# A change to a kernel

A Trainium2 kernel in Tile for eight cores. Each change is traced through the code before it is run; then its result is given, and at the end why.

## The inputs

From the reference program:

~~~python
D_MODEL = 2048
BATCH = 1
SEQ = 256
DEPTH = 1
A_HEADS = 16
A_HEAD_DIM = 128
A_PATTERNS = ((128, 1), (512, 4), (2048, 16))
A_BLOCK = 128
A_WIDTH = A_HEADS * A_HEAD_DIM
B_HEADS = 16
Q_LORA = 512
KV_LORA = 512
QK_NOPE = 128
QK_ROPE = 64
V_HEAD = 128
ROPE_THETA = 10000.0
Q_BLOCK = 128
N_KEYS = 128
N_EXPERTS = N_KEYS * N_KEYS
PEER_HEADS = 8
PEER_QDIM = 256
PEER_TOPK = 16
PEER_CHUNK = 128
LN_EPS = 1e-5
RMS_EPS = 1e-6
ALPHA = (2.0 * DEPTH) ** 0.25
BETA = (8.0 * DEPTH) ** -0.25
NEG = -1e30
IN_SIZES = (A_WIDTH, A_WIDTH, A_WIDTH, Q_LORA, KV_LORA, QK_ROPE, 2 * D_MODEL)
IN_WIDTH = sum(IN_SIZES)
IN_SPLITS = tuple(int(v) for v in np.cumsum(IN_SIZES)[:-1])
kernel_name = 'hybrid_dilated_mla_peer_deepnorm'
~~~

The reference program's inputs, by name, type and shape, before any split over the cores:

~~~text
x: bfloat16 [1, 256, 2048]
w_in: bfloat16 [1, 2048, 11328]
b_gates: bfloat16 [1, 4096]
a_w_out: bfloat16 [1, 2048, 2048]
mla_q_norm: bfloat16 [1, 512]
mla_w_uq: bfloat16 [1, 512, 3072]
mla_kv_norm: bfloat16 [1, 512]
mla_w_ukv: bfloat16 [1, 512, 4096]
mla_w_out: bfloat16 [1, 2048, 2048]
w_out: bfloat16 [1, 2048, 2048]
ln1_g: bfloat16 [1, 2048]
ln1_b: bfloat16 [1, 2048]
peer_w_query: bfloat16 [1, 2048, 2048]
peer_sub_keys_1: bfloat16 [1, 128, 128]
peer_sub_keys_2: bfloat16 [1, 128, 128]
peer_expert_down: bfloat16 [1, 16384, 2048]
peer_expert_up: bfloat16 [1, 16384, 2048]
ln2_g: bfloat16 [1, 2048]
ln2_b: bfloat16 [1, 2048]
~~~

## The kernel

This version passes the check below.

~~~python
import math
import ml_dtypes
import numpy as np
import concourse.bass as bass
import concourse.tile as tile
from concourse import mybir
F32 = mybir.dt.float32
BF = mybir.dt.bfloat16
F16 = mybir.dt.float16
U16 = mybir.dt.uint16
ALU = mybir.AluOpType
AF = mybir.ActivationFunctionType
AX = mybir.AxisListType
GROUPS = [list(range(8))]
ALPHA = 2.0 ** 0.25
KB = 1024
_CORES = ("core_a", "core_b", "hbm")
def input_shard_spec():
    return {
        "a_w_out": (None, None, _CORES),
        "mla_w_uq": (None, None, _CORES),
        "mla_w_ukv": (None, None, _CORES),
        "mla_w_out": (None, None, _CORES),
        "w_out": (None, _CORES, None),
        "peer_w_query": (None, None, _CORES),
        "peer_expert_down": (None, _CORES, None),
        "peer_expert_up": (None, _CORES, None),
    }
def _alibi_tables():
    out = np.zeros((8, 128, 2, 2, 384), dtype=ml_dtypes.bfloat16)
    i = np.arange(256)[:, None]
    j = np.arange(256)[None, :]
    d = i - j
    cnt = ((d >= 0) & (d <= 128)).astype(np.float64)
    cnt += (d >= 0) & (d % 4 == 0)
    cnt += (d >= 0) & (d % 16 == 0)
    for head in range(16):
        slope = 2.0 ** (-8.0 * (head + 1) / 16)
        val = np.where(cnt > 0, -slope * d + np.log(np.maximum(cnt, 0.5)), -1e30)
        hi = val.astype(ml_dtypes.bfloat16)
        lo = np.where(cnt > 0, val - hi.astype(np.float64), 0.0).astype(ml_dtypes.bfloat16)
        for part, m in enumerate((hi, lo)):
            out[head // 2, :, part, head % 2, 0:128] = m[0:128, 0:128]
            out[head // 2, :, part, head % 2, 128:384] = m[128:256, :]
    return out.reshape(8, 128, 1536)
def _rope_table():
    half = 32
    inv = (np.float32(10000.0) ** (-np.arange(half, dtype=np.float32) / half)).astype(np.float32)
    ang = np.arange(256, dtype=np.float32)[:, None] * inv[None, :]
    c = np.cos(ang).T.astype(np.float32)
    s = np.sin(ang).T.astype(np.float32)
    swap = np.zeros((64, 64), np.float32)
    for m in range(64):
        swap[(m + 32) % 64, m] = 1.0
    return np.concatenate(
        [np.concatenate([c, c], 0), np.concatenate([-s, s], 0), swap], 1
    )
def kernel(tc: tile.TileContext, ins: dict, outs: list) -> None:
    nc = tc.nc
    v, sc, te, gp, sy = nc.vector, nc.scalar, nc.tensor, nc.gpsimd, nc.sync
    pid = sy.partition_id()
    pidv = v.partition_id()
    with (
        tc.sbuf_pool(name="arena", bufs=1) as ar,
        tc.sbuf_pool(name="small", bufs=1) as sm,
        tc.sbuf_pool(name="work", bufs=2) as wk,
        tc.psum_pool(name="pmm", bufs=4) as pmm,
        tc.psum_pool(name="plg", bufs=2) as plg,
        tc.psum_pool(name="ptp", bufs=2) as ptp,
    ):
        def at(off, shape, dt, name):
            return ar.tile(shape, dt, name=name, offset=int(off))
        bump = {"p": 36 * KB}
        slots = {}
        def early(shape, dt, name):
            size = int(np.prod(shape[1:])) * mybir.dt.size(dt)
            size = -(-size // 32) * 32
            t = at(bump["p"], shape, dt, name)
            bump["p"] += size
            assert bump["p"] <= 64 * KB, name
            return t
        def early2(shape, dt, name):
            n, offs = slots.setdefault(name, [0, []])
            if n < 2:
                offs.append(bump["p"])
                t = early(shape, dt, f"{name}{n}")
            else:
                t = at(offs[n % 2], shape, dt, f"{name}{n}")
            slots[name][0] += 1
            return t
        def rsqrt(y, x, tmp):
            I32 = mybir.dt.int32
            v.tensor_scalar(tmp.bitcast(I32), x.bitcast(I32), 1, None, op0=ALU.logical_shift_right)
            v.tensor_scalar(y.bitcast(I32), tmp.bitcast(I32), -1.0, 1597463007.0, op0=ALU.mult, op1=ALU.add)
            for _ in range(3):
                v.scalar_tensor_tensor(tmp, y, -0.5, y, op0=ALU.mult, op1=ALU.mult)
                v.tensor_tensor(tmp, tmp, x, op=ALU.mult)
                v.scalar_tensor_tensor(y, tmp, 1.5, y, op0=ALU.add, op1=ALU.mult)
        def mm(name="mm"):
            return pmm.tile([128, 512], F32, name="mm")
        def lg():
            return plg.tile([128, 512], F32, name="lg")
        def xchg(out, in_, **word):
            with tc.collective(replica_groups=GROUPS, shared_outs=[out], sems=1) as cc:
                (s,) = cc.sems
                cc.remote_dma_broadcast_einops(out, in_, remote_sem=s, **word)
                cc.wait_inc(s, 16, acquire=[out])
        class Group:
            def __init__(self, outs):
                self.block = tc.collective(replica_groups=GROUPS, shared_outs=[t[:] for t in outs], sems=len(outs))
                self.cc = self.block.__enter__()
                self.sems = list(self.cc.sems)
            def send(self, out, in_, **word):
                s = self.sems.pop(0)
                self.cc.remote_dma_broadcast_einops(out, in_, remote_sem=s, **word)
                self.cc.wait_inc(s, 16, acquire=[out])
            def close(self):
                self.block.__exit__(None, None, None)
        def load_rows(t, src):
            src = src.rearrange("(k p) c -> p k c", p=128)
            return [lambda k=k: sy.dma_start(out=t[:, k : k + 2], in_=src[:, k : k + 2]) for k in range(0, 16, 2)]
        stack = tc.manual_schedule(
            engines={mybir.EngineType.PE, mybir.EngineType.DVE, mybir.EngineType.Activation, mybir.EngineType.SP}
        )
        stack.__enter__()
        identf = sm.tile([128, 128], F32, name="identf")
        gp.memset(identf[:], 0.0)
        gp.affine_select(
            out=identf[:], in_=identf[:], compare_op=ALU.not_equal, fill=1.0, base=0,
            pattern=[[-1, 128]], channel_multiplier=1,
        )
        identb = sm.tile([128, 128], BF, name="identb")
        identh = sm.tile([128, 128], F16, name="identh")
        onesf = sm.tile([128, 128], F32, name="onesf")
        gp.memset(onesf[:], 1.0 / 2048)
        onesb = sm.tile([128, 2], BF, name="onesb")
        gp.memset(onesb[:], 1.0)
        cmask = sm.tile([128, 128], BF, name="cmask")
        gp.memset(cmask[:], 0.0)
        gp.affine_select(
            out=cmask[:], in_=cmask[:], compare_op=ALU.is_ge, fill=-1e30, base=0,
            pattern=[[-1, 128]], channel_multiplier=1,
        )
        iota16 = sm.tile([128, 16], F16, name="iota16")
        gp.iota(iota16[:], pattern=[[1, 16]], base=0, channel_multiplier=0, allow_small_or_imprecise_dtypes=True)
        xn = at(0, [128, 8, 512], BF, "xn")
        xs = ins["x"][0].rearrange("(c j) (a d) -> a j c d", j=32, a=4)
        for a in range(4):
            (sy if a % 2 == 0 else sc).dma_start(out=xn[32 * a : 32 * a + 32], in_=xs[a])
        w_in = ins["w_in"][0]
        def load_win(t, col, eng=sy):
            src = w_in[:, col].rearrange("(a b j q) c -> a q j b c", a=4, b=8, q=2)
            for a in range(4):
                for q in range(2):
                    eng.dma_start(out=t[32 * a : 32 * a + 32, :, q, :], in_=src[a, q])
        wc = at(96 * KB, [128, 8, 2, 128], BF, "wc")
        load_win(wc[:], bass.ds(pid * 128 + 6144, 128))
        wkr = at(100 * KB, [128, 8, 2, 64], BF, "wkr")
        wqk = [at((102 + 8 * m) * KB, [128, 8, 2, 256], BF, f"wqk{m}") for m in range(2)]
        wv = at(118 * KB, [128, 8, 2, 256], BF, "wv")
        wg = [at((126 + 8 * m) * KB, [128, 8, 2, 256], BF, f"wg{m}") for m in range(2)]
        vrow = sm.tile([4, 128], BF, name="vrow")
        nrow = sm.tile([8, 128], BF, name="nrow")
        gp.dma_start(out=nrow[0:4, :], in_=ins["mla_q_norm"][0].rearrange("(k p) -> k p", k=4))
        gp.dma_start(out=nrow[4:8, :], in_=ins["mla_kv_norm"][0].rearrange("(k p) -> k p", k=4))
        load_win(wkr[:], slice(7168, 7232), gp)
        load_win(wqk[0][:], bass.ds(pid * 256, 256))
        lrow = sm.tile([32, 256], BF, name="lrow")
        for n, nm in enumerate(("ln1_g", "ln1_b", "ln2_g", "ln2_b")):
            sy.dma_start(
                out=lrow[8 * n : 8 * n + 8, :].rearrange("b (a i) -> b a i", a=4),
                in_=ins[nm][0].rearrange("(a b i) -> b a i", a=4, b=8),
            )
        for hf in range(2):
            sy.dma_start(
                out=vrow[2 * hf : 2 + 2 * hf, :],
                in_=ins["b_gates"][0][bass.ds(pid * 256 + 2048 * hf, 256)].rearrange("(m p) -> m p", m=2),
            )
        load_win(wqk[1][:], bass.ds(pid * 256 + 2048, 256))
        load_win(wv[:], bass.ds(pid * 256 + 4096, 256))
        ed = ins["peer_expert_down"][0].rearrange("(e c j) (a d) -> e a j c d", c=4, j=32, a=4)
        EdT, nats = {}, {}
        def load_ed(et):
            nat = at((152, 156, 184, 188, 152, 156, 184, 188, 96, 118, 122, 152, 156, 184, 188, 96)[et] * KB, [128, 4, 512], BF, f"nat{et}")
            for a in range(4):
                sy.dma_start(out=nat[32 * a : 32 * a + 32], in_=ed[et, a])
            nats[et] = nat
        abias = at(149 * KB, [128, 1536], BF, "abias")
        ab_d = nc.inline_tensor(_alibi_tables(), name="c_alibi")
        sy.dma_start(out=abias[:], in_=ab_d[:][bass.ds(pid, 1)].rearrange("o p f -> (o p) f"))
        uq = at(142 * KB, [128, 4, 384], BF, "uq")
        sy.dma_start(out=uq[:], in_=ins["mla_w_uq"][0].rearrange("(k p) c -> p k c", p=128))
        rope_d = nc.inline_tensor(_rope_table(), name="c_rope")
        rope = early([64, 576], F32, "rope")
        sy.dma_start(out=rope[:], in_=rope_d[:])
        ropec, ropes, swp = rope[:, 0:256], rope[:, 256:512], rope[:, 512:576]
        krows = sm.tile([128, 2, 128], BF, name="krows")
        for m in range(2):
            sy.dma_start(out=krows[:, m, :], in_=ins[f"peer_sub_keys_{m + 1}"][0])
        load_ed(0)
        ukv = at(145 * KB, [128, 4, 512], BF, "ukv")
        sy.dma_start(out=ukv[:], in_=ins["mla_w_ukv"][0].rearrange("(k p) c -> p k c", p=128))
        load_win(wg[0][:], bass.ds(pid * 256 + 7232, 256))
        load_ed(1)
        load_win(wg[1][:], bass.ds(pid * 256 + 7232 + 2048, 256))
        awo = at(64 * KB, [128, 16, 256], BF, "awo")
        mwo = at(72 * KB, [128, 16, 256], BF, "mwo")
        wout = at(80 * KB, [128, 2, 2048], BF, "wout")
        wq = at(88 * KB, [128, 8, 2, 256], BF, "wq")
        wq_s = ins["peer_w_query"][0].rearrange("(a b j q) c -> a j b (q c)", a=4, b=8, q=2)
        first = load_rows(awo, ins["a_w_out"][0]) + load_rows(mwo, ins["mla_w_out"][0])
        after = {
            3: [
                lambda k=k, q=q: sy.dma_start(
                    out=wout[:, k, q : q + 512], in_=ins["w_out"][0][128 * k : 128 * k + 128, q : q + 512]
                )
                for q in range(0, 2048, 512)
                for k in range(2)
            ],
            5: [
                lambda a=a, b=b: sy.dma_start(
                    out=wq[32 * a : 32 * a + 32, b : b + 4].rearrange("p b q c -> p b (q c)"), in_=wq_s[a][:, b : b + 4]
                )
                for a in range(4)
                for b in range(0, 8, 4)
            ],
        }
        for f in first:
            f()
        load_ed(2)
        for f in after[3]:
            f()
        load_ed(3)
        chunks = {"n": 0, "limit": 9}
        def blocks(out, lo, src):
            v.transpose(
                out[:].rearrange("p b t q -> p b (t q)").bitcast(F32)[:, :, lo : lo + 32],
                src.bitcast(F32).rearrange("p (b j) -> p b j", j=32),
            )
        def tr_to(n):
            tr(max(0, n - chunks["n"]))
        def tr(n):
            for _ in range(n):
                et, c = divmod(chunks["n"], 4)
                if et >= chunks["limit"]:
                    return
                if c == 0:
                    EdT[et] = at(4 * et * KB, [128, 8, 128, 2], BF, f"EdT{et}")
                blocks(EdT[et], 32 * c, nats[et][:, c, :])
                chunks["n"] += 1
                if c == 3 and et < 4:
                    load_ed(et + 4)
                    for f in after.get(et + 4, ()):
                        f()
                    if et == 3:
                        for n in range(8, 11):
                            load_ed(n)
                elif c == 3 and et < 9:
                    load_ed(et + 7)
        xT = at(160 * KB, [128, 8, 256, 2], BF, "xT")
        for c in range(8):
            blocks(xT, 32 * c, xn[:, c, :])
        v.tensor_copy(identb[:], identf[:])
        vecs = sm.tile([128, 76], F32, name="vecs")
        pst = ptp.tile([128, 1024], BF, name="tp")
        te.transpose(pst[:, 0:8], nrow[:], identb[0:8, 0:8])
        v.tensor_copy(vecs[:, 68:76], pst[:, 0:8])
        gown = sm.tile([128, 1], F32, name="gown")
        v.tensor_copy(gown[:], vecs[:, bass.ds(pidv + 68, 1)])
        bgh = sm.tile([128, 4], F32, name="bgh")
        TILES = [(b, q) for b in range(8) for q in range(2)]
        def proj(out, w, lo, width):
            for n, (b, q) in enumerate(TILES):
                te.matmul(out, w[:, b, q, lo : lo + width], xT[:, b, :, q], start=n == 0, stop=n == 15)
        csend = early([128, 130], F32, "csend")
        ps = mm()
        proj(ps[:, 0:256], wc, 0, 128)
        sc.activation(csend[:, 0:128].bitcast(F16), ps[:, 0:256], AF.Identity, scale=gown[:, 0:1])
        sqc = early([128, 256], BF, "sqc")
        sc.activation(sqc[:], ps[:, 0:256], AF.Square)
        qT = early([128, 2, 256], F16, "qT")
        kT = early([128, 2, 256], F16, "kT")
        vA = early([128, 2, 256], F16, "vA")
        crecv = early([128, 8, 130], F32, "crecv")
        for hh in range(2):
            ps = mm()
            proj(ps[:, 0:256], wqk[0], 128 * hh, 128)
            sc.activation(qT[:, hh, :], ps[:, 0:256], AF.Copy, scale=128.0 ** -0.5)
            if hh == 1:
                ps = lg()
                for t in range(2):
                    te.matmul(
                        ps[:, t : t + 1], sqc[:, 128 * t : 128 * t + 128], onesb[:, 0:1], start=True, stop=True
                    )
                v.tensor_copy(csend[:, 128:130], ps[:, 0:2])
                xchg(crecv[:], csend[:], repeat="R p f -> S p R f")
                v.tensor_copy(identh[:], identf[:])
                sel16f = sm.tile([128, 16], F32, name="sel16f")
                v.tensor_reduce(
                    sel16f[:], identf[:].rearrange("p (r t) -> p t r", t=16), axis=AX.X, op=ALU.add
                )
                sel16 = sm.tile([128, 16], F16, name="sel16")
                v.tensor_copy(sel16[:], sel16f[:])
                tpv = ptp.tile([128, 1024], BF, name="tp")
                te.transpose(tpv[:, 64:68], vrow[:], identb[0:4, 0:4])
                for q in range(2):
                    te.transpose(tpv[:, 32 * q : 32 * q + 32], lrow[:, q::2], identb[0:32, 0:32])
                v.tensor_scalar(bgh[:], tpv[:, 64:68], 0.5, None, op0=ALU.mult)
                v.tensor_copy(
                    vecs[:, 0:64].rearrange("p (n b q) -> p q n b", n=4, q=2),
                    tpv[:, 0:64].rearrange("p (q n b) -> p q n b", q=2, n=4),
                )
                xown = sm.tile([128, 16, 32], F32, name="xown")
                for it in range(2):
                    for q in range(2):
                        v.tensor_scalar(
                            xown[:].rearrange("p (b q) (i t) -> p q i b t", q=2, i=2)[:, q, it],
                            xT[:, :, bass.ds(pidv * 16 + 128 * it, 16), q], ALPHA, None, op0=ALU.mult,
                        )
        for hh in range(2):
            ps = mm()
            proj(ps[:, 0:256], wqk[1], 128 * hh, 128)
            sc.copy(kT[:, hh, :], ps[:, 0:256])
        for t in range(2):
            ps = mm()
            for n, (b, q) in enumerate(TILES):
                te.matmul(
                    ps[:, 0:256], xT[:, b, 128 * t : 128 * t + 128, q], wv[:, b, q, :], start=n == 0, stop=n == 15
                )
            sc.copy(vA[:, t, :], ps[:, 0:256])
        crec = [crecv[:, r, 0:128].bitcast(F16) for r in range(8)]
        ab = abias[:].rearrange("p (s h c) -> p s h c", s=2, h=2)
        asend = [sm.tile([128, 2, 128], F16, name=f"asend{it}") for it in range(2)]
        bsend = [sm.tile([128, 2, 128], F16, name=f"bsend{it}") for it in range(2)]
        qn = early([128, 2, 256], F16, "qn")
        kn = early([128, 2, 256], F16, "kn")
        qr = early([64, 2, 256], F16, "qr")
        krr = early([64, 256], F16, "krr")
        vB = early([128, 2, 256], F16, "vB")
        rms = early([128, 2, 2], F32, "rms")
        rsc = early([128, 2], F32, "rsc")
        units = [(br, hh, it) for it in range(2) for br in "AB" for hh in range(2)]
        state = {}
        def step1(u):
            br, hh, it = units[u]
            L = 128 * (it + 1)
            tk = slice(128 * it, 128 * it + 128)
            ps = lg()
            m = wk.tile([128, 4], F32, name="sm_m")
            if br == "A":
                lo = 0 if it == 0 else 128
                te.matmul(ps[:, 0:L], qT[:, hh, tk], kT[:, hh, 0:L], start=True, stop=False)
                te.matmul(ps[:, 0:L], identb[:], ab[:, 0, hh, lo : lo + L], start=False, stop=False)
                te.matmul(ps[:, 0:L], identb[:], ab[:, 1, hh, lo : lo + L], start=False, stop=True)
                scale = 1.0
            else:
                te.matmul(ps[:, 0:L], qn[:, hh, tk], kn[:, hh, 0:L], start=True, stop=False)
                te.matmul(ps[:, 0:L], qr[:, hh, tk], krr[:, 0:L], start=False, stop=False)
                te.matmul(ps[:, L - 128 : L], identb[:], cmask[:], start=False, stop=True)
                scale = rsc[:, it : it + 1]
            v.reduce_max(m[:, 0:1], ps[:, 0:L], axis=AX.X)
            v.tensor_scalar(m[:, 1:2], m[:, 0:1], scale, -1.0, op0=ALU.mult, op1=ALU.mult)
            e = early2([128, 256], F32, "sm_e")
            sc.activation(e[:, 0:L], ps[:, 0:L], AF.Exp, bias=m[:, 1:2], scale=scale, accum_out=m[:, 2:3])
            state[u] = [m, e]
        def step2(u):
            br, hh, it = units[u]
            L = 128 * (it + 1)
            m, e = state[u]
            v.reciprocal(m[:, 3:4], m[:, 2:3])
            p = early2([128, 256], F16, "sm_p")
            v.tensor_scalar(p[:, 0:L], e[:, 0:L], m[:, 3:4], None, op0=ALU.mult)
            state[u] = p
        def step3(u):
            br, hh, it = units[u]
            L = 128 * (it + 1)
            p = state[u]
            tp = ptp.tile([128, 1024], F16, name="tp")
            for jt in range(it + 1):
                te.transpose(tp[:, 128 * jt : 128 * jt + 128], p[:, 128 * jt : 128 * jt + 128], identh[:])
            pt = early2([128, 256], F16, "sm_pt")
            sc.copy(pt[:, 0:L], tp[:, 0:L])
            state[u] = pt
        def step4(u):
            br, hh, it = units[u]
            pt = state[u]
            vt = vA if br == "A" else vB
            out = (asend if br == "A" else bsend)[it][:, hh, :]
            ps = mm()
            for jt in range(it + 1):
                te.matmul(
                    ps[:, 0:128], vt[:, jt, 128 * hh : 128 * hh + 128], pt[:, 128 * jt : 128 * jt + 128],
                    start=jt == 0, stop=jt == it,
                )
            v.tensor_copy(out, ps[:, 0:128])
        krf = early([64, 256], F32, "krf")
        qrf = early([64, 512], F32, "qrf")
        rt1 = early([64, 512], F32, "rt1")
        rkb = early([128, 256], F32, "rkb")
        def rope_apply(out, src, w, tmp):
            n = w // 256
            ps = mm()
            te.matmul(ps[0:64, 0:w], swp, src, start=True, stop=True)
            def rest():
                v.tensor_tensor(
                    tmp.rearrange("p (n t) -> p n t", n=n), ps[0:64, 0:w].rearrange("p (n t) -> p n t", n=n),
                    ropes.unsqueeze(1).to_broadcast([64, n, 256]), op=ALU.mult,
                )
                v.tensor_tensor(
                    src.rearrange("p (n t) -> p n t", n=n), src.rearrange("p (n t) -> p n t", n=n),
                    ropec.unsqueeze(1).to_broadcast([64, n, 256]), op=ALU.mult,
                )
                v.tensor_tensor(out, src, tmp, op=ALU.add)
            later.append(rest)
        def f_kr():
            ps = mm()
            proj(ps[0:64, 0:256], wkr, 0, 64)
            sc.copy(krf[:], ps[0:64, 0:256])
        diag = early([128, 256], F32, "diag")
        def f_rms():
            ss = early([128, 2, 2], F32, "ss")
            v.tensor_reduce(
                ss[:], crecv[:, :, 128:130].rearrange("p (g r) t -> p g t r", g=2), axis=AX.X, op=ALU.add,
            )
            rmt = early([128, 2, 2], F32, "rmt")
            v.tensor_scalar(ss[:], ss[:], 1.0 / 512, 1e-6, op0=ALU.mult, op1=ALU.add)
            flat = lambda t: t[:].rearrange("p a b -> p (a b)")
            rsqrt(flat(rms), flat(ss), flat(rmt))
            v.tensor_scalar(rsc[:], rms[:, 0, :], 192.0 ** -0.5, None, op0=ALU.mult)
            for t in range(2):
                v.tensor_scalar(
                    diag[:, 128 * t : 128 * t + 128], identf[:], rms[:, 1, t : t + 1], 2048.0,
                    op0=ALU.mult, op1=ALU.mult,
                )
        def f_qr():
            ps = mm()
            for hh in range(2):
                for k in range(4):
                    te.matmul(
                        ps[0:64, 256 * hh : 256 * hh + 256], uq[:, k, 192 * hh + 128 : 192 * hh + 192],
                        crec[k], start=k == 0, stop=k == 3,
                    )
            sc.copy(qrf[:], ps[0:64, :])
        def f_rkb():
            ps = mm()
            te.matmul(ps[:, 0:256], onesf[:], diag[:], start=True, stop=True)
            sc.copy(rkb[:], ps[:, 0:256])
        def f_qn(hh):
            ps = mm()
            for k in range(4):
                te.matmul(ps[:, 0:256], uq[:, k, 192 * hh : 192 * hh + 128], crec[k], start=k == 0, stop=k == 3)
            sc.copy(qn[:, hh, :], ps[:, 0:256])
        def f_kn(hh):
            ps = mm()
            for k in range(4):
                te.matmul(ps[:, 0:256], ukv[:, k, 256 * hh : 256 * hh + 128], crec[4 + k], start=k == 0, stop=k == 3)
            later.append(lambda: v.tensor_tensor(kn[:, hh, :], ps[:, 0:256], rkb[:], op=ALU.mult))
        ukv_v = ukv[:].rearrange("p k (h c) -> p k h c", h=2)
        def f_v(t):
            ps = mm()
            for k in range(4):
                te.matmul(
                    ps[:, 0:256].rearrange("p (h c) -> p h c", h=2), crec[4 + k][:, 128 * t : 128 * t + 128],
                    ukv_v[:, k, :, 128:256], start=k == 0, stop=k == 3,
                )
            sc.activation(vB[:, t, :], ps[:, 0:256], AF.Copy, scale=rms[:, 1, t : t + 1])
        gates = sm.tile([128, 4, 256], F16, name="gates")
        later, now = [], []
        def f_gate(n):
            hf, m = divmod(n, 2)
            ps = mm()
            proj(ps[:, 0:256], wg[hf], 128 * m, 128)
            th = early2([128, 256], F32, "th")
            sc.activation(th[:], ps[:, 0:256], AF.Tanh, bias=bgh[:, n : n + 1], scale=0.5)
            later.append(lambda: v.tensor_scalar(gates[:, n, :], th[:], 0.5, 0.5, op0=ALU.mult, op1=ALU.add))
        def f_rope():
            rope_apply(qr[:].rearrange("p h t -> p (h t)"), qrf[:], 512, rt1[:])
            rope_apply(krr[:], krf[:], 256, rt1[:, 0:256])
        gv = gates[:].rearrange("p (h m) t -> p h m t", h=2)
        tA, yb = {}, {}
        def small(off, shape, dt, name):
            return at(off * KB, shape, dt, name)
        def f_ya(it):
            ps = mm()
            for m in range(2):
                for k in range(16):
                    te.matmul(
                        ps[:, 128 * m : 128 * m + 128], awo[:, k, 128 * m : 128 * m + 128],
                        arecv[it][:, k // 2, k % 2, :], start=k == 0, stop=k == 15,
                    )
            tA[it] = small(128 + it, [128, 2, 128], F32, f"tA{it}")
            v.tensor_tensor(
                tA[it][:], ps[:, 0:256].rearrange("p (m t) -> p m t", m=2), gv[:, 0, :, 128 * it : 128 * it + 128],
                op=ALU.mult,
            )
        def f_yb(it, ms):
            if it not in yb:
                yb[it] = mm()
            for m in ms:
                for k in range(16):
                    te.matmul(
                        yb[it][:, 128 * m : 128 * m + 128], mwo[:, k, 128 * m : 128 * m + 128],
                        brecv[it][:, k // 2, k % 2, :], start=k == 0, stop=k == 15,
                    )
        def f_t(it):
            tk = slice(128 * it, 128 * it + 128)
            tB = small(130 + it, [128, 2, 128], F32, f"tB{it}")
            v.tensor_tensor(tB[:], yb[it][:, 0:256].rearrange("p (m t) -> p m t", m=2), gv[:, 1, :, tk], op=ALU.mult)
            tT = small(132 + 0.5 * it, [128, 2, 128], F16, f"tT{it}")
            v.tensor_tensor(tT[:], tA[it][:], tB[:], op=ALU.add)
            yb[it] = tT
        def f_mix(it):
            tT = yb[it]
            ms = small(144 + 4 * it, [128, 8, 2, 4, 32], F16, f"ms{it}")
            for a in range(4):
                ps = mm()
                for k in range(2):
                    te.matmul(ps[:], tT[:, k, :], wout[:, k, 512 * a : 512 * a + 512], start=k == 0, stop=k == 1)
                src = ps[:].rearrange("p (b j q) -> p b q j", j=32, q=2)
                if a % 2 == 0:
                    sc.copy(ms[:, :, :, a, :], src)
                else:
                    v.tensor_copy(ms[:, :, :, a, :], src)
            group.send(mr[it][:], ms[:].rearrange("p b q a j -> p (b q a j)"), rearrange="R (S t) f -> S (R t) f")
        def flush():
            for f in later:
                f()
            later.clear()
        fill = [
            [f_kr, f_qr, f_rkb, lambda: f_qn(0), lambda: f_qn(1), lambda: f_kn(0), lambda: f_kn(1)],
            [flush, f_rope, lambda: f_v(0), flush], [lambda: f_v(1), lambda: f_gate(0)],
            [lambda: f_gate(1)], [lambda: f_gate(2)], [lambda: f_gate(3)], [lambda: f_ya(0)],
            [lambda: f_yb(0, (0, 1)), lambda: f_t(0)], [lambda: f_mix(0)], [],
        ]
        arecv = [at((168 + 4 * it) * KB, [128, 8, 2, 128], F16, f"arecv{it}") for it in range(2)]
        brecv = [at((176 + 4 * it) * KB, [128, 8, 2, 128], F16, f"brecv{it}") for it in range(2)]
        mr = [at((102 + 4 * it) * KB, [128, 2048], F16, f"mr{it}") for it in range(2)]
        hT = [at((110 + 4 * it) * KB, [128, 8, 16, 16], F16, f"hT{it}") for it in range(2)]
        rrecv = [sm.tile([128, 48], F16, name=f"rrecv{it}") for it in range(2)]
        group = Group([*arecv, *brecv, *mr, *hT, rrecv[0]])
        def send_y(recv, mine):
            group.send(
                recv[:].rearrange("p r h t -> p r (h t)"), mine[:].rearrange("p h t -> p (h t)"),
                repeat="R p f -> S p R f",
            )
        KT = sm.tile([128, 2, 128], BF, name="KT")
        tp = ptp.tile([128, 1024], BF, name="tp")
        for m in range(2):
            te.transpose(tp[:, 128 * m : 128 * m + 128], krows[:, m, :], identb[:])
        v.tensor_copy(KT[:].rearrange("p m k -> p (m k)"), tp[:, 0:256])
        sends = {3: (arecv[0], asend[0]), 5: (brecv[0], bsend[0]), 7: (arecv[1], asend[1]), 9: (brecv[1], bsend[1])}
        f_rms()
        for u in range(10):
            if 1 <= u <= 8:
                step2(u - 1)
            if u < 8:
                step1(u)
            if u != 1:
                now, later[:] = list(later), []
            if u in (3, 5, 7, 8, 9):
                step4(u - 2)
            if u in sends:
                send_y(*sends[u])
            for f in fill[u]:
                f()
            tr((0, 0, 1, 2, 2, 2, 1, 1, 0, 0)[u])
            for f in now:
                f()
            if u in (2, 4, 6):
                step4(u - 2)
            if 1 <= u <= 8:
                step3(u - 1)
            tr((0, 0, 1, 2, 2, 2, 1, 1, 0, 0)[u])
        warm = sm.tile([128, 1], F32, name="warm")
        sc.activation(warm[:], onesf[:, 0:1], AF.Sqrt)
        f_ya(1)
        iot = at(140 * KB, [128, 128, 16], F16, "iot")
        gp.iota(iot[:], pattern=[[1, 128], [0, 16]], base=0, channel_multiplier=0, allow_small_or_imprecise_dtypes=True)
        chunks["limit"] = 16
        tr_to(20)
        def norm_sums(r, r2off, svoff, name):
            r2 = small(r2off, [128, 16, 16], F32, f"r2_{name}")
            sv = small(svoff, [128, 32], F32, f"sv_{name}")
            sc.activation(r2[:], r[:], AF.Square)
            v.tensor_reduce(sv[:, 0:16], r[:].rearrange("p b t -> p t b"), axis=AX.X, op=ALU.add)
            v.tensor_reduce(sv[:, 16:32], r2[:].rearrange("p b t -> p t b"), axis=AX.X, op=ALU.add)
            return r2, sv
        def norm_apply(r, r2, svs, mvoff, n, name, last):
            mv = small(mvoff, [128, 4, 16], F32, f"mv_{name}")
            ps = lg()
            for k, sv in enumerate(svs):
                te.matmul(ps[:, 0:32], onesf[:], sv, start=k == 0, stop=k == len(svs) - 1)
            v.tensor_copy(mv[:, 0, :], ps[:, 0:16])
            v.tensor_tensor(mv[:, 2, :], mv[:, 0, :], mv[:, 0, :], op=ALU.mult)
            v.scalar_tensor_tensor(mv[:, 2, :], ps[:, 16:32], 1e-5, mv[:, 2, :], op0=ALU.add, op1=ALU.subtract)
            sc.activation(mv[:, 3, :], mv[:, 2, :], AF.Sqrt)
            g = vecs[:, 32 * n : 32 * n + 16].unsqueeze(2).to_broadcast([128, 16, 16])
            bvec = vecs[:, 32 * n + 16 : 32 * n + 32].unsqueeze(2).to_broadcast([128, 16, 16])
            v.tensor_tensor(r[:], r[:], mv[:, 0:1, :].to_broadcast([128, 16, 16]), op=ALU.subtract)
            v.tensor_tensor(r2[:], r[:], g, op=ALU.mult)
            v.reciprocal(mv[:, 3, :], mv[:, 3, :])
            v.tensor_tensor(r2[:], r2[:], mv[:, 3:4, :].to_broadcast([128, 16, 16]), op=ALU.mult)
            last(r2, bvec)
        h32 = sm.tile([128, 2, 16, 16], F32, name="h32")
        xown_v = xown[:].rearrange("p b (i t) -> p b i t", i=2)
        ln1 = {}
        def ln1_gather(it):
            ps = lg()
            for b in range(16):
                te.matmul(
                    ps[:, 16 * b : 16 * b + 16], mr[it][:, 128 * b : 128 * b + 128], sel16[:], start=True, stop=True
                )
            rowt = small(133 + it, [128, 16, 16], F32, f"rowt{it}")
            v.tensor_tensor(
                rowt[:], ps[:, 0:256].rearrange("p (b t) -> p b t", b=16), xown_v[:, :, it, :], op=ALU.add,
            )
            ln1[it] = (rowt, *norm_sums(rowt, 135 + it, 137 + it, f"a{it}"))
        def ln1_apply(it):
            rowt, r2, sv = ln1[it]
            hs = small(139 + 0.5 * it, [128, 16, 16], F16, f"hs{it}")
            def ln1_last(tmp, bvec):
                v.tensor_tensor(hs[:], tmp[:], bvec, op=ALU.add)
            norm_apply(rowt, r2, [sv[:]], 137.25 + it, 0, f"a{it}", ln1_last)
            group.send(
                hT[it][:].rearrange("p r b t -> p r (b t)"), hs[:].rearrange("p b t -> p (b t)"),
                repeat="R p f -> S p R f",
            )
        def keep_h(it):
            v.tensor_tensor(
                h32[:, it], ln1[it][1][:], vecs[:, 16:32].unsqueeze(2).to_broadcast([128, 16, 16]), op=ALU.add
            )
        ln1_gather(0)
        ln1_apply(0)
        f_yb(1, (0, 1))
        f_t(1)
        f_mix(1)
        tr_to(30)
        def query(it):
            base = 128 + 6 * it
            qs = small(base, [128, 2, 128], F16, f"qs{it}")
            ps = mm()
            for m in range(2):
                for n, (b, q) in enumerate(TILES):
                    te.matmul(
                        ps[:, 128 * m : 128 * m + 128].rearrange("p (r t) -> p r t", r=8),
                        wq[:, b, q, 128 * m : 128 * m + 128], hT[it][:, :, n, :], start=n == 0, stop=n == 15,
                    )
            sc.copy(qs[:].rearrange("p m t -> p (m t)"), ps[:, 0:256])
            return qs
        def scores(it, qs):
            base = 128 + 6 * it
            ps = lg()
            for m in range(2):
                te.matmul(ps[:, 128 * m : 128 * m + 128], qs[:, m, :], KT[:, m, :], start=True, stop=True)
            S0 = small(base + 1, [128, 2, 128], F32, f"S0{it}")
            sc.copy(S0[:].rearrange("p n k -> p (n k)"), ps[:, 0:256])
            S1 = small(base + 2, [128, 2, 128], F32, f"S1{it}")
            top = sm.tile([128, 2, 16], F32, name=f"top{it}")
            tix = sm.tile([128, 2, 16], U16, name=f"tix{it}")
            for n in range(2):
                v.max(top[:, n, 0:8], S0[:, n, :])
                v.max_index(tix[:, n, 0:8], top[:, n, 0:8], S0[:, n, :])
                v.match_replace(out=S1[:, n, :], in_to_replace=top[:, n, 0:8], in_values=S0[:, n, :], imm_value=-3.0e38)
                v.max(top[:, n, 8:16], S1[:, n, :])
                v.max_index(tix[:, n, 8:16], top[:, n, 8:16], S1[:, n, :])
            tixf = sm.tile([128, 2, 16], F16, name=f"tixf{it}")
            v.tensor_copy(tixf[:], tix[:])
            C0 = small(base + 3, [128, 16, 16], F32, f"C0{it}")
            v.tensor_tensor(
                C0[:], top[:, 0, :].unsqueeze(2).to_broadcast([128, 16, 16]),
                top[:, 1, :].unsqueeze(1).to_broadcast([128, 16, 16]), op=ALU.add,
            )
            C1 = small(base + 4, [128, 256], F32, f"C1{it}")
            ts = sm.tile([128, 16], F32, name=f"ts{it}")
            pos = sm.tile([128, 16], U16, name=f"pos{it}")
            cf = C0[:].rearrange("p a b -> p (a b)")
            v.max(ts[:, 0:8], cf)
            v.max_index(pos[:, 0:8], ts[:, 0:8], cf)
            v.match_replace(out=C1[:], in_to_replace=ts[:, 0:8], in_values=cf, imm_value=-3.0e38)
            v.max(ts[:, 8:16], C1[:])
            v.max_index(pos[:, 8:16], ts[:, 8:16], C1[:])
            return tixf, ts, pos
        def decode(it, tixf, ts, pos):
            base = 128 + 6 * it
            rinfo = sm.tile([128, 3, 16], F16, name=f"rinfo{it}")
            gz = sm.tile([128, 4], F32, name=f"gz{it}")
            ge = sm.tile([128, 16], F32, name=f"ge{it}")
            v.tensor_scalar(gz[:, 0:1], ts[:, 0:1], -1.0, None, op0=ALU.mult)
            sc.activation(ge[:], ts[:], AF.Exp, bias=gz[:, 0:1], accum_out=gz[:, 1:2])
            pu = sm.tile([128, 2, 16], U16, name=f"pu{it}")
            pf = sm.tile([128, 2, 16], F16, name=f"pf{it}")
            v.tensor_scalar(pu[:, 0], pos[:], 4, None, op0=ALU.logical_shift_right)
            v.tensor_scalar(pu[:, 1], pos[:], 15, None, op0=ALU.bitwise_and)
            v.tensor_copy(pf[:], pu[:])
            eq = small(base + 5, [128, 2, 16, 16], F16, f"eq{it}")
            v.tensor_tensor(
                eq[:], pf[:].unsqueeze(3).to_broadcast([128, 2, 16, 16]),
                iota16[:].unsqueeze(1).unsqueeze(1).to_broadcast([128, 2, 16, 16]), op=ALU.is_equal,
            )
            v.tensor_tensor(eq[:], eq[:], tixf[:].unsqueeze(2).to_broadcast([128, 2, 16, 16]), op=ALU.mult)
            with nc.allow_low_precision("one-hot pick of an integer below 128"):
                v.tensor_reduce(rinfo[:, 0:2, :], eq[:], axis=AX.X, op=ALU.add)
            v.reciprocal(gz[:, 2:3], gz[:, 1:2])
            v.tensor_scalar(rinfo[:, 2, :], ge[:], gz[:, 2:3], None, op0=ALU.mult)
            return rinfo
        def route(it, rinfo):
            rsend = sm.tile([16, 8, 48], F16, name=f"rsend{it}")
            tp = ptp.tile([128, 1024], F16, name="tp")
            for q in range(3):
                te.transpose(tp[0:16, 128 * q : 128 * q + 128], rinfo[:, q, :], identh[:])
            v.tensor_copy(
                rsend[:].rearrange("k s (q t) -> k s q t", q=3),
                tp[0:16, 0:384].rearrange("k (q s t) -> k s q t", q=3, s=8),
            )
            (xchg if it else group.send)(rrecv[it][:], rsend[:], rearrange="R p S f -> S (R p) f")
            if it == 0:
                group.close()
            return rrecv[it]
        def onehots(it, rrecv):
            oh2 = small(144, [128, 128, 16], F16, f"oh2{it}")
            oh1 = small(148, [128, 128, 16], F16, f"oh1{it}")
            def rb(q):
                return rrecv[:, 16 * q : 16 * q + 16].unsqueeze(1).to_broadcast([128, 128, 16])
            v.tensor_tensor(oh2[:], rb(1), iot[:], op=ALU.is_equal)
            v.tensor_tensor(oh1[:], rb(0), iot[:], op=ALU.is_equal)
            v.tensor_tensor(oh1[:], oh1[:], rb(2), op=ALU.mult)
            return oh2, oh1
        def gate_matrix(it, oh2, oh1):
            gs = small(176 + 4 * it, [128, 8, 16, 16], F16, f"gs{it}")
            for tg in range(4):
                ps = mm()
                for u in range(4):
                    t = 4 * tg + u
                    te.matmul(ps[:, 128 * u : 128 * u + 128], oh2[:, :, t], oh1[:, :, t], start=True, stop=True)
                src = ps[:].rearrange("p (u s i) -> p s i u", u=4, s=8)
                dst = gs[:, :, :, 4 * tg : 4 * tg + 4]
                if tg % 2 == 0:
                    sc.copy(dst, src)
                else:
                    v.tensor_copy(dst, src)
            G = Gs[it]
            send_G[it](
                G[:].rearrange("p r i t -> p r (i t)"), gs[:].rearrange("p s i t -> p s (i t)"),
                rearrange="R p S f -> S p R f",
            )
            return G
        Gs = [small(184 + 4 * it, [128, 8, 16, 16], F16, f"G{it}") for it in range(2)]
        AT = [small(160 + 4 * it, [128, 16, 8, 16], F16, f"AT{it}") for it in range(2)]
        Eu = {}
        ETS = [*range(8, 14), 14, 15, 1, 2, 0, 3, 4, 5, 6, 7]
        def load_up(lo, hi):
            for et in ETS[lo:hi]:
                off = (96, 100, 104, 118, 122, 152, 156, 0)[et] if et < 8 else 64 + 4 * (et - 8)
                Eu[et] = at(off * KB, [128, 2048], BF, f"Eu{et}")
                for q in range(0, 2048, 1024):
                    sy.dma_start(
                        out=Eu[et][:, q : q + 1024],
                        in_=ins["peer_expert_up"][0][128 * et : 128 * et + 128, q : q + 1024],
                    )
        def down(it, g, after={}):
            ps = mm()
            for et in range(4 * g, 4 * g + 4):
                o = ps[:, 128 * (et % 4) : 128 * (et % 4) + 128].rearrange("p (r t) -> p r t", r=8)
                for n, (b, q) in enumerate(TILES):
                    te.matmul(o, EdT[et][:, b, :, q], hT[it][:, :, n, :], start=n == 0, stop=n == 15)
                after.get(et - 4 * g, lambda: None)()
            sc.activation(AT[it][:, 4 * g : 4 * g + 4].rearrange("p e r t -> p (e r t)"), ps[:], AF.Gelu)
        def weigh(it, G):
            Gv = G[:].rearrange("p r i t -> p i r t")
            for q in range(4):
                d = AT[it][:, 4 * q : 4 * q + 4]
                v.tensor_tensor(d, d, Gv[:, 4 * q : 4 * q + 4], op=ALU.mult)
        def up(it, c, ys, n0):
            ps = mm()
            for et in ETS:
                te.matmul(
                    ps[:].rearrange("p (a f) -> p a f", a=4), AT[it][:, et].rearrange("p r t -> p (r t)"),
                    Eu[et][:].rearrange("p (a c f) -> p c a f", a=4, c=4)[:, c], start=et == ETS[0], stop=et == ETS[-1],
                )
            dst = ys[:, n0 : n0 + 4].rearrange("p (b q) a j -> p q a b j", q=2)
            src = ps[:].rearrange("p (a b j q) -> p q a b j", a=4, b=2, q=2)
            sc.copy(dst[:, 0], src[:, 0])
            v.tensor_copy(dst[:, 1], src[:, 1])
        def send(it, c, n, ys):
            yr = yrs[it, c]
            last.send(yr[:], ys[:].rearrange("p n a j -> p (n a j)"), rearrange="R (S t) f -> S (R t) f")
            return yr
        def gather(it, c, n, yr, rfin, r2, sv):
            ps = lg()
            w = 4 * n
            for b in range(w):
                te.matmul(
                    ps[:, 16 * b : 16 * b + 16], yr[:, 128 * b : 128 * b + 128], sel16[:], start=True, stop=True,
                )
            r = rfin[:, 4 * c : 4 * c + w, :]
            v.scalar_tensor_tensor(
                r, h32[:, it, 4 * c : 4 * c + w, :], ALPHA, ps[:, 0 : 16 * w].rearrange("p (b t) -> p b t", b=w),
                op0=ALU.mult, op1=ALU.add,
            )
            q = r2[:, 4 * c : 4 * c + w, :]
            sc.activation(q, r, AF.Square)
            v.tensor_reduce(sv[:, c, 0:16], r.rearrange("p b t -> p t b"), axis=AX.X, op=ALU.add)
            v.tensor_reduce(sv[:, c, 16:32], q.rearrange("p b t -> p t b"), axis=AX.X, op=ALU.add)
        out_v = outs[0][0].rearrange("(i r t) (a f) -> i a t r f", i=2, r=8, a=8)
        def ln2(it, rfin, r2, svs):
            base = 128 + 4 * it
            oT = small(base + 3, [128, 4, 2, 16, 2], BF, f"oT{it}")
            def last(tmp, bvec):
                for q in range(2):
                    v.tensor_tensor(
                        oT[:].rearrange("p c s t q -> p q s c t")[:, q],
                        tmp[:].rearrange("p (s c q) t -> p q s c t", s=2, q=2)[:, q],
                        bvec.rearrange("p (s c q) t -> p q s c t", s=2, q=2)[:, q], op=ALU.add,
                    )
            norm_apply(rfin, r2, svs, base + 2.5, 1, f"b{it}", last)
            oN = small(base + 3.5, [128, 256], BF, f"oN{it}")
            v.transpose(oN[:].bitcast(F32), oT[:].rearrange("p c s t q -> p (c s t q)").bitcast(F32))
            return oN
        def finish(it, oN):
            orc = orcs[it]
            last.send(orc[:], oN[:], repeat="R p f -> S p R f")
            for a in range(8):
                (sy if it == 0 else (sy, sc, sy, sc, sy, sc, gp, gp)[a]).dma_start(out=out_v[it, a], in_=orc[16 * a : 16 * a + 16])
        send_G = {0: xchg}
        load_up(0, 1)
        qs0 = query(0)
        got = {}
        def second():
            ln1_gather(1)
            tr(4)
        down(0, 0, {0: lambda: got.update(a=scores(0, qs0)), 2: second})
        down(0, 1, {0: lambda: ln1_apply(1)})
        tr_to(42)
        got["i"] = decode(0, *got["a"])
        tr_to(48)
        load_up(1, 6)
        down(0, 2)
        qs1 = query(1)
        load_up(6, 10)
        for it in range(2):
            keep_h(it)
        tr(64)
        load_up(10, 16)
        down(0, 3, {0: lambda: got.update(r=route(0, got["i"])), 1: lambda: got.update(a=scores(1, qs1))})
        oh = onehots(0, got["r"])
        down(1, 0)
        ri1 = decode(1, *got["a"])
        down(1, 1, {3: lambda: got.update(g=gate_matrix(0, *oh))})
        G0 = got["g"]
        down(1, 2, {1: lambda: got.update(r=route(1, ri1))})
        weigh(0, G0)
        oh = onehots(1, got["r"])
        down(1, 3)
        yrs = {
            (i, c): small(off, [128, 512 * n], F16, f"yr{i}{c}")
            for i, c, n, off in ((0, 0, 4, 4), (1, 0, 2, 8), (1, 2, 1, 10), (1, 3, 1, 11))
        }
        orcs = [small(12 + 4 * it, [128, 8, 256], BF, f"orc{it}") for it in range(2)]
        last = Group([Gs[1], yrs[0, 0], yrs[1, 0], yrs[1, 2], orcs[0], yrs[1, 3], orcs[1]])
        send_G[1] = last.send
        sc.activation(warm[:], onesf[:, 0:1], AF.Sqrt)
        ys = small(168, [128, 16, 4, 32], F16, "ys0")
        for c in range(4):
            up(0, c, ys, 4 * c)
            if c == 1:
                G1 = gate_matrix(1, *oh)
            if c == 2:
                weigh(1, G1)
        yr = send(0, 0, 4, ys)
        rf = [small(128 + 4 * it, [128, 16, 16], F32, f"rfin{it}") for it in range(2)]
        r2 = [small(129 + 4 * it, [128, 16, 16], F32, f"r2_b{it}") for it in range(2)]
        sv = [small(130 + 4 * it, [128, 4, 32], F32, f"sv_b{it}") for it in range(2)]
        ysa = small(172, [128, 8, 4, 32], F16, "ys1a")
        up(1, 0, ysa, 0)
        gather(0, 0, 4, yr, rf[0], r2[0], sv[0])
        up(1, 1, ysa, 4)
        yra = send(1, 0, 2, ysa)
        oN = ln2(0, rf[0], r2[0], [sv[0][:, 0]])
        ysb = small(174, [128, 4, 4, 32], F16, "ys1b")
        up(1, 2, ysb, 0)
        yrb = send(1, 2, 1, ysb)
        finish(0, oN)
        gather(1, 0, 2, yra, rf[1], r2[1], sv[1])
        ysc = small(175, [128, 4, 4, 32], F16, "ys1c")
        up(1, 3, ysc, 0)
        yrc = send(1, 3, 1, ysc)
        gather(1, 2, 1, yrb, rf[1], r2[1], sv[1])
        gather(1, 3, 1, yrc, rf[1], r2[1], sv[1])
        oN = ln2(1, rf[1], r2[1], [sv[1][:, c] for c in (0, 2, 3)])
        finish(1, oN)
        last.close()
        stack.__exit__(None, None, None)
~~~

## The check

Each version is built for the chip and then run in the instruction-level simulator with its race detector on. The run must end, and the outputs must be finite and agree with the reference within bounds. A version can fail by a data race, a semaphore race, a deadlock, NaN or inf, wrong values, a read of memory that it has not written, or a refusal by the build. The simulator fills memory that was never written with NaN and refuses most reads of bytes that still belong to an earlier tile. Tile gives a tile its slot at its first write; tiles of one tag take their slots in the order in which the code first writes them, while other ready work may be reordered; a deadlock over slots is found when the kernel is built.

## Change 1, to the kernel above

~~~diff
--- before.py
+++ after.py
@@ -406,7 +406,7 @@
                     tmp.rearrange("p (n t) -> p n t", n=n), ps[0:64, 0:w].rearrange("p (n t) -> p n t", n=n),
                     ropes.unsqueeze(1).to_broadcast([64, n, 256]), op=ALU.mult,
                 )
-                v.tensor_tensor(
+                gp.tensor_tensor(
                     src.rearrange("p (n t) -> p n t", n=n), src.rearrange("p (n t) -> p n t", n=n),
                     ropec.unsqueeze(1).to_broadcast([64, n, 256]), op=ALU.mult,
                 )
@@ -517,7 +517,7 @@
                 for k in range(2):
                     te.matmul(ps[:], tT[:, k, :], wout[:, k, 512 * a : 512 * a + 512], start=k == 0, stop=k == 1)
                 src = ps[:].rearrange("p (b j q) -> p b q j", j=32, q=2)
-                if a % 2 == 0:
+                if it == 1 or a % 2 == 0:
                     sc.copy(ms[:, :, :, a, :], src)
                 else:
                     v.tensor_copy(ms[:, :, :, a, :], src)
@@ -526,9 +526,15 @@
             for f in later:
                 f()
             later.clear()
+        KT = sm.tile([128, 2, 128], BF, name="KT")
+        def f_keys():
+            tp = ptp.tile([128, 1024], BF, name="tp")
+            for m in range(2):
+                te.transpose(tp[:, 128 * m : 128 * m + 128], krows[:, m, :], identb[:])
+            v.tensor_copy(KT[:].rearrange("p m k -> p (m k)"), tp[:, 0:256])
         fill = [
             [f_kr, f_qr, f_rkb, lambda: f_qn(0), lambda: f_qn(1), lambda: f_kn(0), lambda: f_kn(1)],
-            [flush, f_rope, lambda: f_v(0), flush], [lambda: f_v(1), lambda: f_gate(0)],
+            [flush, f_rope, flush, lambda: f_v(0), lambda: f_gate(0)], [lambda: f_v(1), f_keys],
             [lambda: f_gate(1)], [lambda: f_gate(2)], [lambda: f_gate(3)], [lambda: f_ya(0)],
             [lambda: f_yb(0, (0, 1)), lambda: f_t(0)], [lambda: f_mix(0)], [],
         ]
@@ -543,11 +549,6 @@
                 recv[:].rearrange("p r h t -> p r (h t)"), mine[:].rearrange("p h t -> p (h t)"),
                 repeat="R p f -> S p R f",
             )
-        KT = sm.tile([128, 2, 128], BF, name="KT")
-        tp = ptp.tile([128, 1024], BF, name="tp")
-        for m in range(2):
-            te.transpose(tp[:, 128 * m : 128 * m + 128], krows[:, m, :], identb[:])
-        v.tensor_copy(KT[:].rearrange("p m k -> p (m k)"), tp[:, 0:256])
         sends = {3: (arecv[0], asend[0]), 5: (brecv[0], bsend[0]), 7: (arecv[1], asend[1]), 9: (brecv[1], bsend[1])}
         f_rms()
         for u in range(10):
@@ -577,7 +578,7 @@
         iot = at(140 * KB, [128, 128, 16], F16, "iot")
         gp.iota(iot[:], pattern=[[1, 128], [0, 16]], base=0, channel_multiplier=0, allow_small_or_imprecise_dtypes=True)
         chunks["limit"] = 16
-        tr_to(20)
+        tr_to(24)
         def norm_sums(r, r2off, svoff, name):
             r2 = small(r2off, [128, 16, 16], F32, f"r2_{name}")
             sv = small(svoff, [128, 32], F32, f"sv_{name}")
@@ -630,11 +631,12 @@
                 h32[:, it], ln1[it][1][:], vecs[:, 16:32].unsqueeze(2).to_broadcast([128, 16, 16]), op=ALU.add
             )
         ln1_gather(0)
+        tr_to(26)
         ln1_apply(0)
         f_yb(1, (0, 1))
         f_t(1)
         f_mix(1)
-        tr_to(30)
+        tr_to(36)
         def query(it):
             base = 128 + 6 * it
             qs = small(base, [128, 2, 128], F16, f"qs{it}")
@@ -827,23 +829,23 @@
         got = {}
         def second():
             ln1_gather(1)
-            tr(4)
-        down(0, 0, {0: lambda: got.update(a=scores(0, qs0)), 2: second})
-        down(0, 1, {0: lambda: ln1_apply(1)})
-        tr_to(42)
-        got["i"] = decode(0, *got["a"])
-        tr_to(48)
+            tr(2)
+        down(0, 0, {1: second, 3: lambda: ln1_apply(1)})
+        tr(64)
+        down(0, 1)
         load_up(1, 6)
         down(0, 2)
         qs1 = query(1)
-        load_up(6, 10)
+        load_up(6, 16)
+        def both():
+            got.update(a=scores(0, qs0))
+            got.update(i=decode(0, *got["a"]))
+        down(0, 3, {1: both})
+        got.update(a=scores(1, qs1))
+        down(1, 0, {2: lambda: got.update(r=route(0, got["i"]))})
         for it in range(2):
             keep_h(it)
-        tr(64)
-        load_up(10, 16)
-        down(0, 3, {0: lambda: got.update(r=route(0, got["i"])), 1: lambda: got.update(a=scores(1, qs1))})
         oh = onehots(0, got["r"])
-        down(1, 0)
         ri1 = decode(1, *got["a"])
         down(1, 1, {3: lambda: got.update(g=gate_matrix(0, *oh))})
         G0 = got["g"]
~~~

### Trace

1. Hunks in order.
 - `rope_apply`: the second product moves from `v` to `gp.tensor_tensor`. It touches `qrf`/`krf` and `ropec`.
 - `f_mix`: for `it == 1` all four evacuations go to `sc.copy`. It touches `ms1` and PSUM tag `mm`.
 - `KT` and its transposes move into `f_keys`, with a `tp` tile of `ptp`. `fill[1]` and `fill[2]` are reordered.
 - The old `KT` block is removed.
 - `tr_to(20)` becomes 24, `tr_to(26)` is added after `ln1_gather(0)`, and `tr_to(30)` becomes 36.
 - The down/routing section: `scores(0)`, `decode(0)`, `route(0)`, `scores(1)`, `keep_h`, `tr(64)` and the `load_up` calls are reordered. It touches, among others, arena bytes 0-8 KB, 36-64 KB, 64-160 KB, and the small tiles at 128-140 KB.

2. Rope on GpSimd. Operands are `src` = `qrf` or `krf` and `ropec` = `rope[:, 0:256]`, all F32 in SBUF. The PSUM factor stays in the first, Vector product. The Trainium skill's PSUM page bars GpSimd only from PSUM operands, and none is here. The matmul reading `src` and the later `v.tensor_tensor(out, src, tmp, ...)` are tracked through the same tiles, so the in-place write is ordered after the former and before the latter.

3. Fill order. `fill[1]` runs `flush` (the two `kn` products, releasing two `mm` slots), `f_rope` (two `mm` slots), `flush` (released again), then `f_v(0)` and `f_gate(0)`. With `bufs=4`, at most four `mm` tiles are held. The shared `rt1` is used by two closures in sequence on the Vector queue. `vB[:, 1]` is written at u = 2 by `f_v(1)`; its first use is a `jt = 1` B unit, u = 6 in `step4`. `kn`, `qr` and `krr` are written at u = 1 and first read by `step1(2)`. The gate closure of u = 1 stays in `later` and runs as part of `now` at u = 2, before `f_t(0)`.

4. `KT`. `f_keys` runs at u = 2; the first reader is `scores(0, ...)`, far later. `krows` is filled by two DMAs before that, and `identb` exists. The `tp` tile is written and evacuated before `step3(1)` writes its own. Closed by `v.tensor_copy(KT[:]...)`.

5. `f_mix(1)`: the Scalar engine reads PSUM F32 and writes F16 to SBUF, exactly as already done for even `a`. All four `a` values still get one writer.

6. Transpose counts. The loop sums to 2 × 9 = 18. Then come 24, 26, 36, `second` adds 2 to reach 38, and `tr(64)` runs to chunk 64 and returns at `et >= 16`. Loads: finishing et 3 issues nats 7, 8, 9, 10; finishing et 4..8 issues 11..15. Chunk 35 (et 8, c 3) is inside `tr_to(36)`, so `load_ed(15)` is issued before any use. `EdT9` onward covers 36-64 KB, the `early` region; the last accessors there are in the u loop (`step4(7)` at u = 9), before chunk 36. `down(0, 1)` needs et 4..7 and `down(0, 2)` needs et 8..11; all are written by `tr(64)`.

7. `load_up(6, 16)` now comes before `down(0, 3)`. `Eu1` at 100 and `Eu2` at 104 overlap `mr0` (102-106) and `mr1` (106-110), last read by `ln1_gather(0)` and by `ln1_gather(1)` in `second`, both earlier. `Eu0` at 96 overlaps nat 15, and `Eu3..Eu6` overlap nats 9..12, all read by `tr(64)`. `Eu7` at 0 overlaps `EdT0`, which `down(1, 0)` still reads later in the code. The passing kernel has the same shape: `load_up(10, 16)` precedes `down(1, 0)`. So a new tile on bytes of an older one waits for all the older tile's readers, including those written later in the code. Here the SP queue stalls until the et 0 matmuls of `down(1, 0)` finish. Do those need SP? `down(0, 3)`, both `scores` and `down(1, 0)` up to et 0 use PE, Vector and Scalar with data already received. No cycle runs through this wait, provided step 8 lets PE progress.

8. Small tiles. For it = 1, `scores` has base 134: `qs1` 134-134.5, `S0` at 135-136, `S1` at 136-137, `C0` at 137-138, `C1` at 138-139. `norm_sums(rowt, 135 + it, ...)` put `r2_a0` at 135-136 (16·16·4 = 1024 B) and `r2_a1` at 136-137. Who reads those last? `keep_h(it)` reads `ln1[it][1][:]`, which is `r2`, on the Vector engine. Before the change, `keep_h` for both came before `scores(1, qs1)`. Now `got.update(a=scores(1, qs1))` comes first, then `down(1, 0, ...)`, then `keep_h`.

9. Following that. `S0` of it 1 is first written by `sc.copy(S0[:]..., ps[:, 0:256])`. Its bytes are exactly `r2_a0`'s, which still has a reader, `keep_h(0)`. By the rule in step 7 the copy waits for `keep_h(0)`. On the Vector queue, `v.max(top[:, n, 0:8], S0[:, n, :])` of `scores(1)` precedes `keep_h(0)` and waits for that copy. The Trainium skill's PSUM page calls the Vector queue strict FIFO, and DVE and Activation are both under `tc.manual_schedule`, so code order stands. The cycle is: Scalar copy → `keep_h(0)` → (queue) `v.max` → Scalar copy. Likewise `v.match_replace(out=S1...)` would wait for `keep_h(1)`, behind itself on the same queue.

10. Could `keep_h` be served from elsewhere? `h32` is written only there, and `ln1[it]` is never rebound after `ln1_gather`, so the read is really of `r2_a0`. Does it = 0 suffer too? Its `scores` tiles lie at 129-133 and `eq` at 133-134, clear of 135. Only it = 1 collides.

11. Remaining order: `route(0)` runs after et 2 in `down(1, 0)`, after `decode(0)` in `both`, and `onehots(0)` follows. `ge`, `gz`, `rinfo` and `ts` are separate `sm` tiles. Nothing there precedes the cycle.

12. Weighing: the rope, `KT`, fill and transpose moves close. The moved `keep_h` makes a slot wait that can never be met on the fixed queues, on every schedule. Were the older tile instead dropped, `keep_h` would be a stale read (G), but the `Eu7`/`EdT0` pair of the passing code indicates waiting. The forecast is a deadlock, found while building.

Verdict before the run: it deadlocks (chance of passing: 4 in 100).

### Result

The version deadlocked.

~~~text
concourse.bass_interp.DeadlockException: Deadlock detected!
Tile S01_1674 (needed by I-1675, InstTensorCopy from kernel.py::658) is waiting for a slot of tag 'offset=138240 bytes=1024 bufs=1 align_bytes=32' of pool 'arena' (bufs=1); all of that tag's slots are held by r2_a0_1059.
If the tiles on a line above must be live at the same time, raise bufs= for their tag or give some of them another tag.
If tiles on the same bytes must be live at the same time, give one of them other bytes, for example with offset= or a larger ring window.
Core 0, ins I-1679, InstMax from kernel.py::663 deadlocked waiting for instruction I-1675, InstTensorCopy from kernel.py::658 to complete in instruction I-1679
Core 0, ins I-1680, InstMaxIndex from kernel.py::664 deadlocked waiting for instruction I-1675, InstTensorCopy from kernel.py::658 to complete in instruction I-1680
Core 0, ins I-1680, InstMaxIndex from kernel.py::664 deadlocked waiting for instruction I-1679, InstMax from kernel.py::663 to complete in instruction I-1680
Core 0, ins I-1681, InstMatchReplace from kernel.py::665 deadlocked waiting for instruction I-1675, InstTensorCopy from kernel.py::658 to complete in instruction I-1681
Core 0, ins I-1681, InstMatchReplace from kernel.py::665 deadlocked waiting for instruction I-1679, InstMax from kernel.py::663 to complete in instruction I-1681
Core 0, ins I-1681, InstMatchReplace from kernel.py::665 deadlocked waiting for instruction I-1680, InstMaxIndex from kernel.py::664 to start in instruction I-1681
Core 0, ins I-1682, InstMax from kernel.py::666 deadlocked waiting for instruction I-1681, InstMatchReplace from kernel.py::665 to complete in instruction I-1682
Core 0, ins I-1683, InstMaxIndex from kernel.py::667 deadlocked waiting for instruction I-1682, InstMax from kernel.py::666 to complete in instruction I-1683
[cut]
~~~

## Trying a fix

Steps 8 and 9 found it: `S01` is it = 1's `S0` at 135 KB, offset 138240 with 1024 bytes, and `r2_a0` holds that slot for `keep_h(0)`. The copy at line 658 waits, and `v.max` at 663 waits behind it. `S1` on `r2_a1` mirrors it.

~~~diff
--- before.py
+++ after.py
@@ -842,8 +842,8 @@
             got.update(i=decode(0, *got["a"]))
         down(0, 3, {1: both})
+        for it in range(2):
+            keep_h(it)
         got.update(a=scores(1, qs1))
         down(1, 0, {2: lambda: got.update(r=route(0, got["i"]))})
-        for it in range(2):
-            keep_h(it)
         oh = onehots(0, got["r"])
         ri1 = decode(1, *got["a"])
~~~

Both `keep_h` reads now precede `scores(1, qs1)` on the Vector queue, so `r2_a0` and `r2_a1` are free before `S0` and `S1` are written. `ln1_apply(1)` has already filled `r2_a1`, and `qs1` ends at 134.5 KB, below both. `C0`, `C1` and `eq1` fall on finished tiles. The risk is a fault that the build's deadlock hid, in the GpSimd product or the `Eu7` wait; neither shows one when traced, so a pass is likely. Chance of passing: 90 in 100.

The patched version passed the check.

The run confirms that moving both `keep_h` calls ahead of `scores(1, qs1)` ends the deadlock, and no second fault shows; the patched version was not run on a chip. The patch cures the fault. It gives up the later place of `keep_h`, behind the `down(1, 0)` products, and nothing else of the change. `S0` and `S1` on free bytes should end this wait too, but that was not tried. The rope, `KT` and fill hunks were not tested alone.

## Why change 1 failed

A tile placed on another's bytes waits for the last use of the tile written there earlier, even where that use stands later in the code. The message shows that wait, and `manual_schedule` keeps Vector in code order, so a reader that stands behind the waiting work can never release the slot.

Before the change, both `keep_h` calls stood ahead of `scores(1, qs1)`. That order protected `S0` and `S1` alike.

On a chip. The build stops while the instructions are being ordered, so no program exists and nothing reaches a chip.

The trace in hindsight. The forecast was right, and by the true cause. Steps 8 and 9 decided it, and both hold.

Step 7 inferred the waiting rule from the passing kernel's `Eu7` load ahead of `down(1, 0)`, and step 9 applied it. The message confirms it, and settles step 12's open alternative of a stale read in favour of waiting. The rope, `KT` and fill moves stand in the patched version too, which passes.

To carry over. When a change moves the last use of a tile at a fixed offset under manual scheduling, list every later tile on those bytes. Check that the moved use waits neither for the new tile's first write nor for anything that depends on it, whether through its data or through its place in a queue.
